# A change to a kernel

A Trainium2 kernel in raw Bass for eight cores. Each change is traced through the code before it is run; then its result is given, and at the end why.

## The inputs

From the reference program:

~~~python
D_MODEL = 2048
BATCH = 4
SEQ = 2048
DEPTH = 2
DEC_BATCH = 128
DEC_SEQ = 8
PAST_LEN = 16384
PAGE_SIZE = 128
D_POOL = D_MODEL // 4
D_SCONV = 3 * D_MODEL // 8
D_CCONV = D_MODEL - D_POOL - D_SCONV
POOL_WINDOWS = (2, 4, 8, 16)
N_POOL_GROUPS = len(POOL_WINDOWS)
POOL_GROUP = D_POOL // N_POOL_GROUPS
POOL_BUF = max(POOL_WINDOWS) - 1
SCONV_K = 3
CCONV_K = 31
FFN_CONV_K = 3
D_FF = 5632
D_IN = D_POOL + 3 * D_SCONV + 2 * D_CCONV
EPS = 1e-6
kernel_name = "hybrid_pool_shortconv_conformer_decoder_step"
def setup_inputs(seed: int = 0) -> dict:
    key = jax.random.key(seed)
    ks = jax.random.split(key, 24)
    f32 = jnp.float32
    nrm = lambda k, shape, s: jax.random.normal(k, shape, f32) * s
    return {
        "x_prompt": nrm(ks[0], (BATCH, SEQ, D_MODEL), 1.0),
        "x_sample": nrm(ks[1], (DEC_BATCH, DEC_SEQ, D_MODEL), 1.0),
        "state_pool": nrm(ks[2], (DEPTH, DEC_BATCH, POOL_BUF, D_POOL), 1.0),
        "state_sconv": nrm(ks[3], (DEPTH, DEC_BATCH, SCONV_K - 1, D_SCONV), 1.0),
        "state_cconv": nrm(ks[4], (DEPTH, DEC_BATCH, CCONV_K - 1, D_CCONV), 0.5),
        "state_ffn": nrm(ks[5], (DEPTH, DEC_BATCH, FFN_CONV_K - 1, 2 * D_FF), 1.0),
        "norm1_g": 1.0 + nrm(ks[6], (DEPTH, D_MODEL), 0.02),
        "w_in": nrm(ks[7], (DEPTH, D_MODEL, D_IN), D_MODEL ** -0.5),
        "pool_w": nrm(ks[8], (DEPTH, N_POOL_GROUPS, POOL_GROUP, POOL_GROUP), POOL_GROUP ** -0.5),
        "pool_scale": 1.0 + nrm(ks[9], (DEPTH, D_POOL), 0.02),
        "sconv_w": nrm(ks[10], (DEPTH, SCONV_K, D_SCONV), SCONV_K ** -0.5),
        "cconv_w": nrm(ks[11], (DEPTH, CCONV_K, D_CCONV), CCONV_K ** -0.5),
        "cconv_b": nrm(ks[12], (DEPTH, D_CCONV), 0.02),
        "cconv_norm_g": 1.0 + nrm(ks[13], (DEPTH, D_CCONV), 0.02),
        "w_out": nrm(ks[14], (DEPTH, D_MODEL, D_MODEL), D_MODEL ** -0.5),
        "norm2_g": 1.0 + nrm(ks[15], (DEPTH, D_MODEL), 0.02),
        "w_up": nrm(ks[16], (DEPTH, D_MODEL, 2 * D_FF), D_MODEL ** -0.5),
        "ffn_conv_w": nrm(ks[17], (DEPTH, FFN_CONV_K, 2 * D_FF), FFN_CONV_K ** -0.5),
        "w_down": nrm(ks[18], (DEPTH, D_FF, D_MODEL), D_FF ** -0.5),
        "final_norm_g": 1.0 + nrm(ks[19], (D_MODEL,), 0.02),
    }
~~~

## The kernel

This version passes the check below. Parts that the changes do not touch are left out, as marked.

~~~python
from contextlib import ExitStack
import numpy as np
import concourse.bass as bass
import concourse.mybir as mybir
from concourse.bass_utils import run_bass_kernel_spmd
F32 = mybir.dt.float32
BF16 = mybir.dt.bfloat16
AF = mybir.ActivationFunctionType
ALU = mybir.AluOpType
MUL, ADD, SUB = ALU.mult, ALU.add, ALU.subtract
AX = mybir.AxisListType
D = 2048
DEPTH = 2
SEQ = 2048
D_POOL, D_SC, D_CC = 512, 768, 768
D_FF = 5632
D_IN = 4352
HC = 586
# ... lines 19 to 23 left out
PLAIN = range(40, 44)
DOWNS = [[(0, 20), (20, 24)], [(0, 20), (20, 20)]]
GROUPS = (0, 1, 2, 3, 4, 10, 5, 6, 7, 8, 9)
WORKED = [*UPS[0], *PLAIN, *UPS[1]]
ENDING = WORKED[-1]
F_ROW, NF_ROW = 40, 4
NP = 1072
NS = 128
T = NP + NS
KEEP = 30
W = T - KEEP
LO_GLU, LO_SHORT, LO_POOL = (0, 30), (27, 30), (15, 30)
LO = 30
# ... lines 37 to 77 left out
        taps = np.zeros((32, D_CC), np.float32)
        taps[:31] = inp["cconv_w"][l]
        taps = taps.reshape(8, 4, 6, 4, 32).transpose(1, 4, 2, 0, 3)
# ... lines 81 to 87 left out
    def hit(self, *key):
        self.n += self.step
        self.seen[key] = self.n
        return self.sem, self.step
    def at(self, *key):
        if self.book is None:
            return self.sem, self.step
        return self.sem, self.book[self.name][key]
    def last(self):
        return self.sem, self.n
def weight_ring(uses):
    place, holder, p = {}, {}, 0
    for key, nk, freed in uses:
# ... lines 101 to 115 left out
def _emit(nc, book):
    def din(name, shape):
        return nc.dram_tensor(name, list(shape), F32, kind="ExternalInput").ap()
    def dout(name, shape):
        return nc.dram_tensor(name, list(shape), F32, kind="ExternalOutput").ap()
# ... lines 121 to 129 stand in the diff
    ident_d = din("ident", [128, 128])
    fng_d = din("fng", [1, D])
    w_in_d = din("w_in", [DEPTH, D, D_IN])
    pool_w_d = din("pool_w", [DEPTH, 4, 128, 128])
    w_out_d = din("w_out", [DEPTH, D, D])
    w_up_d = din("w_up", [DEPTH, D, 2 * D_FF])
# ... lines 136 to 147 stand in the diff
        return es.enter_context(nc.sbuf_tensor("sb_" + name, shape, dt))
    big = sb("big", [128, 7 * 8 * HC], BF16)
    hR = sb("hR", [128, 16 * T], BF16)
    ws = sb("ws", [128, 4, 1024], BF16)
    mixR = sb("mix", [128, 16 * W], BF16)
# ... lines 153 to 160 left out
    identF = sb("identF", [128, 128], F32)
# ... lines 162 to 170 left out
    first2 = cst[:, 96:98]
    EW = 1206
# ... lines 173 to 186 stand in the diff
    s1, u2 = E[2][:, 0:HC], E[2][:, HC:2 * HC]
    bigF = big[:].bitcast(F32)
# ... lines 189 to 192 left out
    ps_all = es.enter_context(nc.psum_tensor("ps", [128, 4096], F32))
# ... lines 194 to 196 left out
    def sig(name, step=1):
        s = Sig(es.enter_context(nc.semaphore(name)), step, name, book)
        seen[name] = s.seen
        return s
    pe_done = sig("tensor_done")
    act_done = sig("scalar_done")
    dve_done = sig("vector_done")
    ident_in = sig("ident_landed", 16)
    mvec_in = [sig(f"mixer_vectors_landed{k}", 16) for k in range(DEPTH)]
    fvec_in = sig("ffn_vectors_landed", 16)
    cst_in = sig("constants_landed", 16)
    x_in = [sig(f"x_landed{k}", 16) for k in range(16)]
# ... lines 209 to 224 stand in the diff
        o = VOFF[name] + c
# ... lines 226 to 263 left out
    NK = NP - LO
    VT_P, VS = 544, 574
    SHIFT_W = 1070
    S_OFF = [NP - lo for lo in LO_SHORT]
    FS_OFF = NK
    P_OFF, PS_OFF = 15, 15 + NK
# ... lines 270 to 272 left out
    LAST = DEPTH - 1
# ... lines 274 to 278 left out
    pool_after = {2: (3,), 3: (2,), 4: (1, 0)}
    pool_before = {3: 3, 4: 2, 5: 0}
# ... lines 281 to 304 left out
    for l in range(DEPTH):
# ... lines 306 to 320 left out
        for part, units in enumerate(UPS):
# ... lines 322 to 326 left out
            for pr in range(8):
                for c in blocks:
                    freed = ("D", l, part, 2 * pr + 1) if c == blocks[-1] else ("chunk", l, part, 2 * pr + 1, c)
# ... lines 330 to 339 left out
        return (3, 2, 1) if (UPS[part][-1] - f) % 2 == 0 else (0, 1, 2)
# ... lines 341 to 366 stand in the diff
                yield slot(12 + j)[32 * s:32 * s + 32, 0:SHIFT_W], vbf(i)[32 * j:32 * j + 32, s:s + SHIFT_W], (l, i, j, s)
    @block.sync
    def _(sp):
        for dc in range(16):
            if dc in (3, 6):
                kind = "G" if dc == 3 else "A"
                sp.wait_ge(*w_in[place[(kind, 0, 0)][0]].at(kind, 0, 0))
# ... lines 374 to 390 stand in the diff
            sp.dma_start(out=uraw_d[l, n], in_=rawb[n % 4]).then_inc(*raw_out[n % 4].hit(l, n))
        def raw_load(l, n, side):
            before = worked_before(PLAIN[n])
            sp.wait_ge(*dve_done.at("c3", "f", l, (before, side), 2, 1))
            sp.wait_ge(*act_done.at("op", l, before, side))
            sp.wait_ge(*raw_out[(2 * n + side) % 4].at(l, 2 * n + side))
            sp.dma_start(out=E[side][:, 0:W], in_=uraw_d[l, 2 * n + side]).then_inc(*raw_in[side].hit(l, PLAIN[n]))
        def x_load(phase, dc):
            if phase == ("O", 0):
                src = xin_d[dc, :, LO:T]
            else:
                src = xres_d[dc]
# ... lines 403 to 407 left out
        def x_stream(phase, norm):
            for dc in range(16):
# ... lines 410 to 413 left out
                elif 0 < dc < 13:
                    sp.wait_ge(*x_out[dc - 1].last())
                    if norm is not None:
                        sp.wait_ge(*act_done.at("h", norm, dc - 1))
                    x_load(phase, dc + 3)
                if phase[2:] == (0,) and dc in (2, 6, 10):
# ... lines 420 to 447 stand in the diff
            for dc in (9, 10):
                x_load(("O", l), dc)
            if l < LAST:
                sp.wait_ge(*dve_done.at("ev", "O", l, 0))
# ... lines 452 to 479 left out
            else:
                states_out(10)
                sp.wait_ge(*pe_done.at("P4", l, ENDING))
                for dc in range(4):
                    x_load(("D", l, 1), dc)
                sp.wait_ge(*dve_done.at("slot", l, ENDING))
# ... lines 486 to 498 stand in the diff
        for n, (key, src, nk, _freed) in enumerate(loads):
            kind, l, i = key[:3]
# ... lines 501 to 504 left out
            half, before = place[key]
            for ended in before:
                pool.wait_ge(*pe_done.at(*ended))
            dst = wide(half, nk) if kind in "OD" else wr[:, half * 8:half * 8 + nk, :]
# ... lines 509 to 519 left out
    def _(pe):
        held = [None] * 8
# ... lines 522 to 533 left out
        def bank(user, freed):
            k = turn["bank"] % 2
            turn["bank"] += 1
            claim([6 + k], freed)
            bank_of[user] = pC[:, k * 512:k * 512 + 512]
            return bank_of[user]
# ... lines 540 to 548 left out
        def proj(key, lo, gates=None, middle=None):
            half, _ = place[key]
            pe.wait_ge(*w_in[half].at(*key))
            ps = tile(key, (act_done, ("raw",) + key[1:]) if key[0] == "U" else (dve_done, ("ev",) + key))
            blocks = cols_at(T - lo) if key[0] == "A" else thirds(T - lo)
            src = hB if key[0] == "U" else hA[:, :, lo:T]
            for k in range(16):
                if gates is not None:
                    pe.wait_ge(*act_done.at(*gates, k))
                if k == 8 and middle is not None:
                    middle()
                for p0, c0, n in blocks:
                    ins = pe.matmul(ps[:, p0:p0 + n], lhsT=wr[:, half * 8 + k, :], rhs=src[:, k, c0:c0 + n], start=(k == 0), stop=(k == 15))
            ins.then_inc(*pe_done.hit(*key))
        def first_projections():
# ... lines 564 to 566 left out
                tiles.append((place[key][0], tile(key, (dve_done, ("ev",) + key)), thirds(T) if kind == "G" else cols_at(T)))
            for k in range(16):
                pe.wait_ge(*(dve_done if k % 2 else act_done).at("h", 0, k))
                for kind, (half, ps, blocks) in zip("GA", tiles):
                    if k == 0:
                        pe.wait_ge(*w_in[half].at(kind, 0, 0))
                    for p0, c0, n in blocks:
                        ins = pe.matmul(ps[:, p0:p0 + n], lhsT=wr[:, half * 8 + k, :], rhs=hA[:, k, c0:c0 + n], start=(k == 0), stop=(k == 15))
                    if k == 15:
                        ins.then_inc(*pe_done.hit(kind, 0, 0))
        def norm_sums(norm, after, lo):
# ... lines 578 to 583 left out
            tile_of[key] = []
            c0 = 0
            for dst, m in ((b0, 512), (b1, 512), (spare[0], 512 - width), (spare[1], T - lo - 1536 + width)):
                ins = pe.matmul(dst[:, 0:m], lhsT=onesB[:], rhs=fin_n[:, c0:c0 + m], start=True, stop=True)
# ... lines 588 to 605 stand in the diff
                pe.wait_ge(*s.at(l, i))
# ... lines 607 to 609 left out
            for q in range(8):
                for p0, c0, n in blocks:
                    for j in range(4):
                        u = u0 + 4 * q + c0
# ... lines 614 to 625 stand in the diff
            for p0, c0, n in thirds(W):
                ins = pe.matmul(ps[:, p0:p0 + n], lhsT=poolw[:, g, :], rhs=slot(kslot[g])[:, c0:c0 + n], start=True, stop=True)
            ins.then_inc(*pe_done.hit("Q", l, g))
        def product(name, l, f, ps, lhsT, rhs, start):
            for k in range(8):
                for p0, c0 in ((0, 0), (512, HC // 2)):
                    ins = pe.matmul(ps[:, p0:p0 + HC // 2], lhsT=lhsT[:, k, :], rhs=rhs[:, k, c0:c0 + HC // 2],
# ... lines 633 to 666 left out
        def down(l, part, dc, steps, ps=None):
# ... lines 668 to 670 left out
                ps = side_tile(key, dc % 2, (dve_done, ("ev",) + key))
            order = [c + k for c in down_blocks(l, part) for k in range(4)]
            for n in steps:
# ... lines 674 to 680 left out
                for p0, c0, m in thirds(W):
                    ins = pe.matmul(ps[:, p0:p0 + m], lhsT=w, rhs=act_slot(f0 + k)[:, c0:c0 + m],
# ... lines 683 to 685 left out
                elif dc % 2 and k % 4 == 3:
                    ins.then_inc(*pe_done.hit("chunk", l, part, dc, k - 3))
            return ps
        pe.wait_ge(*dve_done.at("ones"))
        for l in range(DEPTH):
            for i in range(6):
# ... lines 692 to 710 stand in the diff
                pe.wait_ge(*dve_done.at("csum", l, 5))
                for p0, c0, n in thirds(W):
                    ins = pe.matmul(ps[:, p0:p0 + n], lhsT=onesB[:], rhs=slot(15)[:, c0:c0 + n], start=True, stop=True)
# ... lines 714 to 725 stand in the diff
                    proj(("B", l, i), LO, middle=lambda: conv31(l, 5))
                elif i in pool_before:
# ... lines 728 to 739 stand in the diff
                key = ("O", l, dc)
# ... lines 741 to 743 left out
                ps = tile(key, (dve_done, ("ev",) + key))
                for j, k in enumerate(out_order):
                    w = wide(place[("O", l, dc // 2, k // 4)][0])[:, k % 4, dc % 2 * 128:dc % 2 * 128 + 128]
                    if dc == 0 and k in mix_gate:
                        s, ev = mix_gate[k]
                        pe.wait_ge(*s.at(*ev))
                    for p0, c0, n in thirds(W):
                        ins = pe.matmul(ps[:, p0:p0 + n], lhsT=w, rhs=slot(kslot[k])[:, c0:c0 + n],
# ... lines 752 to 759 left out
            for part, units in enumerate(UPS):
# ... lines 761 to 773 left out
                down(l, part, 0, (nf - 1,), ps0)
# ... lines 775 to 780 stand in the diff
            for kc in range(16):
                if ti == 0 and kc == 15:
                    pe.wait_ge(*dve_done.at("ev", "D", LAST, 1, 15))
                pe.matmul(ps[0:n, kc * 128:kc * 128 + 128], lhsT=x_tile(("D", LAST, 1), kc)[:, c0:c0 + n], rhs=identF[:], is_transpose=True,
                          start=(kc % 4 == 0), stop=False)
            for k in range(NF_ROW):
                if ti == 0:
                    pe.wait_ge(*wrow_in.at(k))
                    pe.wait_ge(*dve_done.at("slot", LAST, F_ROW + k))
                for db in range(4):
                    ins = pe.matmul(ps[0:n, db * 512:db * 512 + 512], lhsT=act_slot(F_ROW + k)[:, c0:c0 + n], rhs=wrow[:, k, db * 512:db * 512 + 512],
                                    start=False, stop=(k == NF_ROW - 1))
# ... lines 793 to 799 stand in the diff
                act.wait_ge(*dve_done.at("n", norm, c - 2))
            act.activation(out=(total if c == 0 else E[c % 2])[:, 0:n], in_=x[:, 0:n], func=AF.Square).then_inc(*act_done.hit("nsq", norm, c))
            if norm or c % 2 == 0:
                act.activation(out=h, in_=x[:, 0:n], func=AF.Copy, scale=V(gname, c)).then_inc(*act_done.hit("h", norm, c))
        def inverse_root(key, pieces, out, inv_n):
            act.wait_ge(*pe_done.at(*key))
            for src, dst in pieces:
                act.activation(out=dst, in_=src, func=AF.Ln, bias=epsT[:], scale=inv_n).then_inc(*act_done.hit(*key))
            act.wait_ge(*act_done.last())
# ... lines 809 to 841 stand in the diff
            if i > 3:
                act.wait_ge(*dve_done.at("taps", l, i - 1))
            ps = tile_of[("K", l, i)]
# ... lines 845 to 858 left out
        def pool_out(l, g):
            act.wait_ge(*pe_done.at("Q", l, g))
            act.activation(out=by3(slot(kslot[g])), in_=spread(tile_of[("Q", l, g)], W), func=AF.Copy, scale=V("psc", g)).then_inc(*act_done.hit("Q", l, g))
        def first_tap(l, i, kind, dst, ext, s_off, ready, wname, ci):
            act.wait_ge(*dve_done.at(*ready))
# ... lines 864 to 870 stand in the diff
        def first_sums(l, part, f):
# ... lines 872 to 889 left out
        def old_state(l, f, side):
# ... lines 891 to 893 left out
            before = worked_before(f)
            if before is not None:
                act.wait_ge(*dve_done.at("c3", "f", l, (before, side), 2, 1))
# ... lines 897 to 904 stand in the diff
            if before is not None:
                act.wait_ge(*dve_done.at("slot", l, before))
# ... lines 907 to 925 left out
        for l in range(DEPTH):
# ... lines 927 to 944 stand in the diff
                    act.wait_ge(*pe_done.at("K", l, i - 1))
                for dst, src, key in shifts(1, l, i):
                    act.dma_start(out=dst, in_=src).then_inc(*shifted[1].hit(*(key[:2] if key[2:] == (3, 3) else key)))
# ... lines 948 to 961 stand in the diff
                    pool_out(l, pool_before[i])
                if i == 0:
# ... lines 964 to 980 stand in the diff
                    act.wait_ge(*x_out[dc].at("D", l - 1, 1))
            for dc in range(16):
                act.wait_ge(*dve_done.at("ev", "O", l, dc))
# ... lines 984 to 1028 left out
        for ti, (_c, n, _d, _r) in enumerate(rows_y):
# ... lines 1030 to 1041 left out
    def _(v):
# ... lines 1043 to 1060 left out
            v.tensor_tensor(out=by3(x), in0=spread(tile_of[key], W), in1=by3(x), op=ADD).then_inc(*dve_done.hit("ev", *key))
# ... lines 1062 to 1137 left out
        for l in range(DEPTH):
# ... lines 1139 to 1144 left out
            def taps(i, part):
                room, parts = tap_room(i)
                t0, t1 = parts[part]
                n = t1 - t0
# ... lines 1149 to 1155 stand in the diff
                v.tensor_tensor(out=prod, in0=windows(E[i % 2], VS + t0 * 16, n), in1=tap_weights(i, t0, n), op=MUL).then_inc(*dve_done.hit())
                v.wait_ge(*dve_done.last())
                if part == 0:
                    v.tensor_reduce(out=dst, in_=prod.rearrange("p t n -> p n t"), op=ADD, axis=AX.X).then_inc(*dve_done.hit())
# ... lines 1160 to 1167 left out
            def conv_sum(i):
                v.wait_ge(*act_done.at("csq", l, i))
                v.wait_ge(*dve_done.last())
                v.tensor_tensor(out=slot(15) if i == 5 else tb1, in0=tb1, in1=E[2][:, 0:W], op=ADD).then_inc(*dve_done.hit("csum", l, i))
            def norm_in(i):
                if i == 0:
                    v.wait_ge(*act_done.at("R", "csum", l))
                v.scalar_tensor_tensor(out=ccf(i), in0=ccf(i), scalar=V("cg", i), in1=tb1, op0=MUL, op1=MUL).then_inc(*dve_done.hit("cn", l, i))
# ... lines 1176 to 1188 stand in the diff
                    m = 368 - (2 * sh - 1) * 16
                    v.wait_ge(*dve_done.last())
                    v.tensor_tensor(out=nxt[:, sh:PS_OFF], in0=cur[:, sh:PS_OFF], in1=cur[:, 0:PS_OFF - sh], op=ADD).then_inc(*dve_done.hit())
                    v.tensor_tensor(out=nxt[:, PS_OFF:PS_OFF + m], in0=cur[:, PS_OFF:PS_OFF + m],
                                    in1=cur[:, PS_OFF + sh * 16:PS_OFF + sh * 16 + m], op=ADD).then_inc(*dve_done.hit())
# ... lines 1194 to 1200 left out
                v.tensor_tensor(out=d[:, FIRST - LO:FIRST - LO + 16], in0=f16b, in1=E0[:, p0:p0 + 16], op=SUB).then_inc(*dve_done.hit("pd", l, g))
# ... lines 1202 to 1208 left out
            for i in range(6):
# ... lines 1210 to 1213 left out
                if i > 0:
                    parts = len(tap_room(i - 1)[1])
                    tap_matrices(i - 1)
                    for part in range(parts // 2):
                        taps(i - 1, part)
                v.wait_ge(*act_done.at("sg", l, i))
                v.tensor_tensor(out=tb0[:, 0:n], in0=tb0[:, 0:n], in1=R0[:, lg:T], op=MUL).then_inc(*dve_done.hit())
# ... lines 1221 to 1227 stand in the diff
                t0 = NP - 30 - lg
                v.tensor_tensor(out=Eb[:, VT_P:VT_P + n - t0], in0=ps[:, t0:n], in1=tb0[:, t0:n], op=MUL).then_inc(*dve_done.hit("ev", "A", l, i))
                if i > 0:
                    for part in range(parts // 2, parts):
# ... lines 1232 to 1234 left out
            for i in range(6):
# ... lines 1236 to 1240 left out
                v.wait_ge(*dve_done.last())
                v.tensor_tensor(out=tb0[:, 0:n], in0=tb0[:, 0:n], in1=R0[:, ls:T], op=MUL).then_inc(*dve_done.hit())
                if i == 0:
                    tap_matrices(5)
                    conv_sum(4)
# ... lines 1246 to 1258 stand in the diff
                conv3(tb0, "s", l, i, Eb, S_OFF[l], "sw", i)
                v.tensor_tensor(out=tb0[:, 0:W], in0=tb0[:, 0:W], in1=R0[:, LO:T], op=MUL).then_inc(*dve_done.hit())
                if i == 0:
                    taps(5, 0)
# ... lines 1263 to 1267 left out
                v.tensor_tensor(out=by3(slot(kslot[4 + i])), in0=spread(tile_of[("B", l, i)], W), in1=by3(tb0[:, 0:W]), op=MUL).then_inc(*dve_done.hit("ev", "B", l, i))
                if i == 0:
                    taps(5, 2)
                    taps(5, 3)
                if i == 2:
# ... lines 1273 to 1286 stand in the diff
            v.wait_ge(*act_done.at("R", "S", 2 * l + 1))
# ... lines 1288 to 1317 left out
                        v.tensor_tensor(out=E[side][:, 0:W], in0=E[side][:, 0:W], in1=R0[:, LO:T], op=MUL).then_inc(*dve_done.hit("ev", "U", l, f, side))
# ... lines 1319 to 1322 left out
        for ti, (_c, n, _d, _r) in enumerate(rows_y):
# ... lines 1324 to 1326 left out
    es.close()
# ... lines 1328 to 1333 stand in the diff
    return a.reshape(11, 128, 2, 4, 34).transpose(4, 2, 0, 3, 1).reshape(34, 2 * D_FF)
def _unjmajor(a, R):
    return np.ascontiguousarray(np.transpose(a.reshape(R, 16, a.shape[-1])[::-1], (1, 0, 2)))
def kernel(**inp):
    inp = {k: np.asarray(v) for k, v in inp.items()}
# ... lines 1339 to 1342 left out
    ident = np.eye(128, dtype=np.float32)
    in_maps = []
    for c in range(NCORES):
        b, half = c // 2, c % 2
        sl = slice(16 * c, 16 * c + 16)
# ... lines 1348 to 1357 left out
        cst[:, 64:96] = np.tile(np.eye(32, dtype=np.float32), (4, 1))
# ... lines 1359 to 1367 stand in the diff
            "fng": np.asarray(inp["final_norm_g"], np.float32).reshape(1, D),
            "ident": ident,
            "w_in": inp["w_in"],
            "pool_w": inp["pool_w"],
# ... lines 1372 to 1377 left out
    R = res.results
    B = 4
    y_prompt = np.zeros((B, SEQ, D), np.float32)
    y_sample = np.zeros((128, 8, D), np.float32)
    new_pool_p = np.zeros((DEPTH, B, 15, D_POOL), np.float32)
    new_sconv_p = np.zeros((DEPTH, B, 2, D_SC), np.float32)
    new_cconv_p = np.zeros((DEPTH, B, 30, D_CC), np.float32)
    new_ffn_p = np.zeros((DEPTH, B, 2, 2 * D_FF), np.float32)
    new_pool_s = np.zeros((DEPTH, 128, 15, D_POOL), np.float32)
    new_sconv_s = np.zeros((DEPTH, 128, 2, D_SC), np.float32)
    new_cconv_s = np.zeros((DEPTH, 128, 30, D_CC), np.float32)
    new_ffn_s = np.zeros((DEPTH, 128, 2, 2 * D_FF), np.float32)
    for c in range(NCORES):
        b, half = c // 2, c % 2
        r = R[c]
        sl = slice(16 * c, 16 * c + 16)
        if half == 0:
            y_prompt[b, 0:NY] = r["yp"]
# ... lines 1396 to 1410 stand in the diff
~~~

## The check

Each version is built for the chip and then run in the instruction-level simulator with its race detector on. The run must end, and the outputs must be finite and agree with the reference within bounds. A version can fail by a data race, a semaphore race, a deadlock, NaN or inf, wrong values, a read of memory that it has not written, or a refusal by the build. The simulator fills memory that was never written with NaN and refuses most reads of bytes that still belong to an earlier tile. The race detector takes semaphore waits and drains, with what follows from them, as order. Queue order serves between TensorE's matmuls and transposes, except in the row-tile case below; on another engine it does not order a compute instruction's write after an earlier compute instruction's read, whatever the distance. It also counts as data races, when nothing orders them, two engines on one PSUM bank and 32-partition quadrant, reads included; two matmuls from different row tiles of one tiling mode into one bank and quadrant; and two Pool instructions in which different Q7 cores both read or both write the same 16 partitions, the cores being counted from each operand's start partition. A wait on an engine's compute instruction covers its earlier compute instructions. Most reads of SBUF or PSUM bytes last written under another tensor's name are refused, padding included.

## Change 1, to the kernel above

~~~diff
--- before.py
+++ after.py
@@ -121,9 +121,9 @@
     xin_d = din("xT", [16, 128, T])
     xres_d = nc.dram_tensor("xres", [16, 128, W], F32, kind="Internal").ap()
     uraw_d = nc.dram_tensor("uraw", [DEPTH, 8, 128, W], F32, kind="Internal").ap()
-    stp_d = din("st_pool", [DEPTH, 240, D_POOL])
-    sts_d = din("st_sconv", [DEPTH, 32, D_SC])
-    stc_d = din("st_cconv", [DEPTH, 480, D_CC])
+    stp_d = din("st_pool", [DEPTH, 4, 128, 240])
+    sts_d = din("st_sconv", [DEPTH, 6, 128, 32])
+    stc_d = din("st_cconv", [DEPTH, 6, 128, 480])
     stf_d = din("st_ffn", [DEPTH, 11, 128, 256])
     vecs_d = din("vecs", [DEPTH, 128, NV])
     cst_d = din("cst", [128, 98])
@@ -136,12 +136,9 @@
     w_down_d = din("w_down", [DEPTH, D_FF, D])
     yp_d = dout("yp", [NY, D])
     ys_d = dout("ys", [NS, D])
-    o_pool_p = dout("o_pool_p", [DEPTH, 15, D_POOL])
-    o_sconv_p = dout("o_sconv_p", [DEPTH, 2, D_SC])
-    o_cconv_p = dout("o_cconv_p", [DEPTH, 30, D_CC])
-    o_pool_s = dout("o_pool_s", [DEPTH, 240, D_POOL])
-    o_sconv_s = dout("o_sconv_s", [DEPTH, 32, D_SC])
-    o_cconv_s = dout("o_cconv_s", [DEPTH, 480, D_CC])
+    o_pool = dout("o_pool", [DEPTH, 4, 128, 255])
+    o_sconv = dout("o_sconv", [DEPTH, 6, 128, 34])
+    o_cconv = dout("o_cconv", [DEPTH, 6, 128, 510])
     o_ffn = dout("o_ffn", [DEPTH, 11, 128, 8 * 34])
     es = ExitStack()
     def sb(name, shape, dt):
@@ -173,14 +170,12 @@
     PW = 1425
     TB0, TB1 = 3 * EW, 3 * EW + T
     OX = TB1 + W
-    ar = sb("ar", [128, OX + 1024], F32)
+    ar = sb("ar", [128, OX + 784], F32)
     E = [ar[:, k * EW:(k + 1) * EW] for k in range(3)]
     tb0 = ar[:, TB0:TB0 + T]
     tb1 = ar[:, TB1:TB1 + W]
     PB = [ar[:, k * PW:(k + 1) * PW] for k in range(3)]
     f16b = ar[:, 3 * PW:3 * PW + 16]
-    stg = [ar[:, OX + 128 * k:OX + 128 * k + 128] for k in range(4)]
-    tailb = [ar[:, OX + 512 + 128 * k:OX + 640 + 128 * k] for k in range(2)]
     stX = [ar[:, OX + 256 * k:OX + 256 * k + 256].rearrange("p (a b) -> p a b", b=32) for k in range(2)]
     oS = ar[:, OX + 512:OX + 784].rearrange("p (a b) -> p a b", b=34)
     fin_n = E[2].bitcast(BF16)
@@ -209,16 +204,19 @@
     x_out = [sig(f"x_stored{k}", 16) for k in range(16)]
     w_in = [sig(f"weights_landed{k}", 16) for k in range(NHALF)]
     pw_in = sig("pool_weights_landed", 16)
-    st_in = [sig(f"state_landed{k}", 16) for k in range(4)]
+    cs_in = [sig(f"conv_state_landed{k}", 16) for k in range(2)]
+    ss_in = [sig(f"short_state_landed{k}", 16) for k in range(2)]
+    ps_in = sig("pool_state_landed", 16)
     fst_in = [sig(f"ffn_state_landed{k}", 16) for k in range(2)]
     raw_out = [sig(f"plain_chunk_stored{k}", 16) for k in range(4)]
     raw_in = [sig(f"plain_chunk_landed{k}", 16) for k in range(2)]
     shifted = [sig(f"shifted_copies_landed{k}", 16) for k in range(2)]
     wrow_in = sig("row_weights_landed", 16)
     fng_in = sig("final_gain_landed", 16)
-    tail_out = [sig(f"tail_stored{k}", 16) for k in range(2)]
+    cs_out = [sig(f"conv_state_stored{k}", 16) for k in range(2)]
+    ss_out = [sig(f"short_state_stored{k}", 16) for k in range(2)]
+    ps_out = sig("pool_state_stored", 16)
     fs_out = sig("ffn_state_stored", 16)
-    shift_out = sig("old_states_stored", 16)
     y_out = [sig(f"y_stored{k}", 16) for k in range(3)]
     block = es.enter_context(nc.Block())
     def V(name, c=0, n=1):
@@ -341,26 +339,7 @@
     def worked_before(f):
         n = WORKED.index(f)
         return WORKED[n - 1] if n else None
-    def state_rows(n):
-        return [(r, min(120, n - r)) for r in range(0, n, 120)]
-    def state_source(key):
-        kind, l, i = key
-        src, n = {"cs": (stc_d, 480), "ss": (sts_d, 32), "ps": (stp_d, 240)}[kind]
-        return n, src[l, :, i * 128:(i + 1) * 128]
-    stage_of, held, n_st = {}, [None] * 4, 0
-    for l in range(DEPTH):
-        order = [("cs", l, i) for i in range(6)]
-        for i in range(6):
-            order.append(("ss", l, i))
-            order += [("ps", l, g) for g in pool_after.get(i, ())]
-        for key in order:
-            at = []
-            for _r in state_rows(state_source(key)[0]):
-                at.append((n_st % 4, held[n_st % 4]))
-                held[n_st % 4] = key
-                n_st += 1
-            stage_of[key] = at
-    tile_of, bank_of, tails_end = {}, {}, {}
+    tile_of, bank_of = {}, {}
     def shifts(q, l, i):
         for j in (2 * q, 2 * q + 1):
             for s in range(4):
@@ -374,17 +353,35 @@
             if dc == 15:
                 sp.wait_ge(*act_done.at("h", 0, 0))
             sp.dma_start(out=x_start(dc), in_=xin_d[dc]).then_inc(*x_in[dc].hit("start"))
-        def state(key):
-            rows, src = state_source(key)
-            for (k, before), (r0, n) in zip(stage_of[key], state_rows(rows)):
-                if before is not None:
-                    sp.wait_ge(*pe_done.at(*before))
-                    if before[1] < key[1]:
-                        sp.wait_ge(*act_done.at("fst", before[1], ENDING, 1))
-                sp.dma_start(out=stg[k][0:n, :], in_=src[r0:r0 + n, :]).then_inc(*st_in[k].hit(*key, r0))
+        def conv_state(l, i):
+            if i < 2:
+                sp.wait_ge(*dve_done.at("E", l))
+            else:
+                sp.wait_ge(*dve_done.at("taps", l, i - 2))
+                sp.wait_ge(*cs_out[i % 2].at(l, i - 2))
+            sp.dma_start(out=E[i % 2][:, VS + NS:VS + NS + 480], in_=stc_d[l, i]).then_inc(*cs_in[i % 2].hit(l, i))
+        def short_state(l, i):
+            if i < 2:
+                sp.wait_ge(*dve_done.at("taps", l, 4 + i))
+                sp.wait_ge(*cs_out[i].at(l, 4 + i))
+            elif i == 2:
+                sp.wait_ge(*dve_done.at("c3", "s", l, 0, 2, 1))
+            else:
+                sp.wait_ge(*dve_done.at("pd", l, pool_before[i]))
+                sp.wait_ge(*ps_out.at(l, pool_before[i]))
+            sp.dma_start(out=E[i % 2][:, S_OFF[l] + NS:S_OFF[l] + NS + 32], in_=sts_d[l, i]).then_inc(*ss_in[i % 2].hit(l, i))
+        def pool_state(l, i, g):
+            if g == 0:
+                sp.wait_ge(*dve_done.at("pd", l, 1))
+                sp.wait_ge(*ps_out.at(l, 1))
+            else:
+                sp.wait_ge(*dve_done.at("pz", l, i))
+            sp.dma_start(out=PB[0][:, PS_OFF + NS:PS_OFF + NS + 240], in_=stp_d[l, g]).then_inc(*ps_in.hit(l, g))
         def ffn_states(l, n):
             if n >= 2:
                 sp.wait_ge(*act_done.at("fst", l, 4 * GROUPS[n - 2] + 3, 1))
+            elif l > 0:
+                sp.wait_ge(*act_done.at("fst", l - 1, 4 * GROUPS[10 - n] + 3, 1))
             sp.dma_start(out=stX[n % 2], in_=stf_d[l, GROUPS[n]].rearrange("p (a b) -> p a b", b=32)).then_inc(*fst_in[n % 2].hit(l, GROUPS[n]))
         def raw_store(l, n):
             sp.wait_ge(*act_done.at("raw", l, PLAIN[n // 2], n % 2))
@@ -420,28 +417,28 @@
                     for side in range(2):
                         raw_load(phase[1], dc // 4 + 1, side)
         for l in range(DEPTH):
-            state(("cs", l, 0))
+            conv_state(l, 0)
+            conv_state(l, 1)
             if l > 0:
                 sp.wait_ge(*dve_done.at("slot", l - 1, ENDING))
             sp.dma_start(out=vecs[:, NVM:NV], in_=vecs_d[l, :, NVM:NV]).then_inc(*fvec_in.hit(l))
             for i in range(6):
-                state(("cs", l, i + 1) if i < 5 else ("ss", l, 0))
                 sp.wait_ge(*dve_done.at("v", l, i))
                 if i > 0:
                     sp.wait_ge(*pe_done.at("K", l, i - 1))
                 for dst, src, key in shifts(0, l, i):
                     sp.dma_start(out=dst, in_=src).then_inc(*shifted[0].hit(*(key[:2] if key[2:] == (1, 3) else key)))
+                if 0 < i < 5:
+                    conv_state(l, i + 1)
             for i in range(6):
-                if i > 0:
-                    state(("ss", l, i))
-                for g in pool_after.get(i, ()):
-                    state(("ps", l, g))
+                short_state(l, i)
                 if i == 0 and l > 0:
                     for dc in range(12, 16):
                         sp.wait_ge(*x_out[dc].last())
                 for dc in range(2 * i, min(2 * i + 2, 9)):
                     x_load(("O", l), dc)
-            sp.wait_ge(*pe_done.at("ss", l, 5))
+                for g in pool_after.get(i, ()):
+                    pool_state(l, i, g)
             ffn_states(l, 0)
             ffn_states(l, 1)
             sp.wait_ge(*pe_done.at("B", l, 5))
@@ -486,13 +483,11 @@
                 for dc in range(4, 16):
                     sp.wait_ge(*dve_done.at("ev", "D", l, 1, dc - 4))
                     x_load(("D", l, 1), dc)
-            sp.dma_start(out=o_pool_s[l, 8 * 16:15 * 16, :], in_=stp_d[l, 0:7 * 16, :]).then_inc(*shift_out.hit("p", l))
-            sp.dma_start(out=o_cconv_s[l, 8 * 16:30 * 16, :], in_=stc_d[l, 0:22 * 16, :]).then_inc(*shift_out.hit("c", l))
         sp.dma_start(out=gfin, in_=fng_d.broadcast_to([128, D])).then_inc(*fng_in.hit("fng"))
         for ti, (_c, n, dst, r0) in enumerate(rows_y):
             sp.wait_ge(*dve_done.at("y", ti))
             sp.dma_start(out=dst[r0:r0 + n, :], in_=ybuf[ti % 3][0:n, :]).then_inc(*y_out[ti % 3].hit(ti))
-        for s in (*tail_out, fs_out, shift_out, *y_out):
+        for s in (*cs_out, *ss_out, ps_out, fs_out, *y_out):
             sp.wait_ge(*s.last())
     @block.gpsimd
     def _(pool):
@@ -588,18 +583,6 @@
                 tile_of[key].append((dst[:, 0:m], c0, m))
                 c0 += m
             ins.then_inc(*pe_done.hit(*key))
-        def state_T(key):
-            rows, _ = state_source(key)
-            ps = bank(key, (act_done, key))
-            for (k, _), (r0, n) in zip(stage_of[key], state_rows(rows)):
-                pe.wait_ge(*st_in[k].at(*key, r0))
-                ins = pe.transpose(out=ps[:, r0:r0 + n], in_=stg[k][0:n, :], identity=identF[0:n, 0:n])
-            ins.then_inc(*pe_done.hit(*key))
-        def tails(key, parts):
-            pe.wait_ge(*dve_done.at(*key))
-            for w, src, n in parts:
-                ps = bank(("tail", w) + key, (act_done, ("tail", w) + key))
-                pe.transpose(out=ps[0:n, 0:128], in_=src, identity=identF[:]).then_inc(*pe_done.hit("tail", w, *key))
         def conv31(l, i):
             ps = (between if i == 5 else tile)(("K", l, i), (act_done, ("K", l, i)))
             for s in shifted:
@@ -614,12 +597,6 @@
                         ins = pe.matmul(ps[32 * j:32 * j + 32, p0:p0 + n], lhsT=tapm[:, 4 * q + j, :], rhs=slot(12 + j)[:, u:u + n],
                                         start=(q == 0), stop=(q == 7))
             ins.then_inc(*pe_done.hit("K", l, i))
-        def glu_tails(l, i):
-            tails(("ev", "A", l, i), [(0, E[i % 2][:, VT_P:VT_P + 30], 30), (1, E[i % 2][:, VS:VS + 128], 128)])
-        def sconv_tails(l, i):
-            tails(("ev", "H", l, i), [(0, E[i % 2][:, S_OFF[l] - 2:S_OFF[l] + 32], 34)])
-        def pool_tails(l, g):
-            tails(("ev", "P", l, g), [(0, PB[0][:, PS_OFF - 15:PS_OFF], 15), (1, PB[0][:, PS_OFF:PS_OFF + 128], 128)])
         def pool_product(l, g):
             pe.wait_ge(*dve_done.at("pd", l, g))
             ps = between(("Q", l, g), (act_done, ("Q", l, g)))
@@ -692,19 +669,12 @@
                 if i == 0 and l == 0:
                     first_projections()
                     norm_sums(0, ("G", 0, 0), 0)
-                    pe.wait_ge(*ident_in.at("ident"))
-                    state_T(("cs", l, i))
                     continue
                 proj(("G", l, i), LO_GLU[l], ("h", 2 * l) if i == 0 else None)
                 if i == 0:
                     norm_sums(2 * l, ("G", l, 0), LO_GLU[l])
+                proj(("A", l, i), LO_GLU[l])
                 if i > 0:
-                    state_T(("cs", l, i))
-                proj(("A", l, i), LO_GLU[l])
-                if i == 0:
-                    state_T(("cs", l, i))
-                else:
-                    glu_tails(l, i - 1)
                     conv31(l, i - 1)
             def norm_sum():
                 ps = between(("csum", l), (act_done, ("csum", l)))
@@ -714,12 +684,7 @@
                 ins.then_inc(*pe_done.hit("csum", l))
             for i in range(6):
                 proj(("C", l, i), LO_SHORT[l], middle=norm_sum if i == 2 else None)
-                if i == 0:
-                    glu_tails(l, 5)
-                if i in pool_before:
-                    pool_tails(l, pool_before[i])
                 proj(("H", l, i), LO_SHORT[l], middle=(lambda: pool_product(l, 1)) if i == 5 else None)
-                state_T(("ss", l, i))
                 if i == 3:
                     pe.wait_ge(*pw_in.at(l))
                 if i == 0:
@@ -728,12 +693,8 @@
                     proj(("B", l, i), LO, middle=lambda: pool_product(l, pool_before[i]))
                 else:
                     proj(("B", l, i), LO)
-                sconv_tails(l, i)
                 for g in pool_after.get(i, ()):
                     proj(("P", l, g), LO_POOL[l])
-                    state_T(("ps", l, g))
-                    if g == 0:
-                        pool_tails(l, 1)
             mix_gate = {15: (act_done, ("cn", l, 5)), 0: (act_done, ("Q", l, 0)), 9: (dve_done, ("ev", "B", l, 5))}
             mix_gate[10] = (act_done, ("cn", l, 5))
             for dc in range(16):
@@ -775,6 +736,7 @@
                 down(l, part, 1, (nf - 1,), ps1)
                 for dc in range(2, 16):
                     down(l, part, dc, range(nf))
+        pe.wait_ge(*ident_in.at("ident"))
         for ti, (c0, n, _d, _r) in enumerate(rows_y):
             ps = pRow[ti % 2]
             claim(range(4 * (ti % 2), 4 * (ti % 2) + 4), (dve_done, ("y", ti)))
@@ -793,7 +755,6 @@
             ins.then_inc(*pe_done.hit("row", ti))
     @block.scalar
     def _(act):
-        tail_n = [0]
         def x_done(norm, c, gname, x, h, total):
             n = W if norm else T
             if c > 2:
@@ -809,33 +770,17 @@
             act.activation(out=out, in_=out, func=AF.Exp, scale=-0.5).then_inc(*act_done.hit("R", *key))
         def norm_root(norm, lo):
             inverse_root(("S", norm), [(src, R0[:, lo + c0:lo + c0 + n]) for src, c0, n in tile_of[("S", norm)]], R0[:, lo:T], 1.0 / D)
-        def state_copy(key, dst, freed):
-            act.wait_ge(*pe_done.at(*key))
-            act.wait_ge(*dve_done.at(*freed))
-            act.activation(out=dst, in_=bank_of[key][:, 0:state_source(key)[0]], func=AF.Copy).then_inc(*act_done.hit(*key))
-        def cs_copy(l, i):
-            state_copy(("cs", l, i), E[i % 2][:, VS + NS:VS + NS + 480], ("taps", l, i - 2) if i > 1 else ("E", l))
-        def tails(key, parts):
-            for w, n, dst in parts:
-                b = tail_n[0] % 2
-                tail_n[0] += 1
-                act.wait_ge(*pe_done.at("tail", w, *key))
-                if tail_out[b].n:
-                    act.wait_ge(*tail_out[b].last())
-                act.activation(out=tailb[b][0:n, :], in_=bank_of[("tail", w) + key][0:n, 0:128], func=AF.Copy).then_inc(*act_done.hit("tail", w, *key))
-                act.wait_ge(*act_done.last())
-                r = 0
-                for d in dst:
-                    act.dma_start(out=d, in_=tailb[b][r:r + d.shape[0], :]).then_inc(*tail_out[b].hit(w, r, *key))
-                    r += d.shape[0]
-        def glu_tails(l, i):
-            tails(("ev", "A", l, i), [(0, 30, [o_cconv_p[l, :, i * 128:(i + 1) * 128]]),
-                                      (1, 128, [o_cconv_s[l, 0:8 * 16, i * 128:(i + 1) * 128]])])
-        def sconv_tails(l, i):
-            tails(("ev", "H", l, i), [(0, 34, [o_sconv_p[l, :, i * 128:(i + 1) * 128], o_sconv_s[l, :, i * 128:(i + 1) * 128]])])
-        def pool_tails(l, g):
-            tails(("ev", "P", l, g), [(0, 15, [o_pool_p[l, :, g * 128:(g + 1) * 128]]),
-                                      (1, 128, [o_pool_s[l, 0:8 * 16, g * 128:(g + 1) * 128]])])
+        def conv_state_out(l, i):
+            act.wait_ge(*cs_in[i % 2].at(l, i))
+            act.wait_ge(*dve_done.at("ev", "A", l, i))
+            act.dma_start(out=o_cconv[l, i], in_=E[i % 2][:, VT_P:VS + 480]).then_inc(*cs_out[i % 2].hit(l, i))
+        def short_state_out(l, i):
+            act.wait_ge(*dve_done.at("ev", "H", l, i))
+            act.dma_start(out=o_sconv[l, i], in_=E[i % 2][:, S_OFF[l] - 2:S_OFF[l] + 32]).then_inc(*ss_out[i % 2].hit(l, i))
+        def pool_state_out(l, g):
+            act.wait_ge(*ps_in.at(l, g))
+            act.wait_ge(*dve_done.at("ev", "P", l, g))
+            act.dma_start(out=o_pool[l, g], in_=PB[0][:, PS_OFF - 15:PS_OFF + 240]).then_inc(*ps_out.hit(l, g))
         def conv_out(l, i):
             act.wait_ge(*pe_done.at("K", l, i))
             c = LO - KEEP
@@ -864,7 +809,7 @@
             lo, e0 = conv_start(kind, l)
             act.activation(out=dst[:, lo:NK], in_=ext[:, e0:e0 + NK - lo], func=AF.Copy, scale=V((wname, 0), ci)).then_inc(*act_done.hit("t0", kind, l, i, 0))
             if kind == "s":
-                act.wait_ge(*act_done.at("ss", l, i))
+                act.wait_ge(*ss_in[i % 2].at(l, i))
             act.activation(out=dst[:, NK:W], in_=ext[:, s_off + 32:s_off + 32 + NS], func=AF.Copy, scale=V((wname, 0), ci)).then_inc(*act_done.hit("t0", kind, l, i, 1))
         def quarter(name, l, f, ps, dst):
             act.activation(out=by2(dst), in_=two(ps), func=AF.Copy).then_inc(*act_done.hit(name, l, f))
@@ -897,8 +842,10 @@
             act.activation(out=E[side][:, FS_OFF + NS:FS_OFF + NS + 32], in_=stX[n % 2][:, ch, :], func=AF.Copy).then_inc(*act_done.hit("fst", l, f, side))
         def new_state(l, f, side):
             if f % 4 == 0 and side == 0:
-                for t in (tails_end[l] if f == 0 else [fs_out.at(l, GROUPS[GROUPS.index(f // 4) - 1])]):
-                    act.wait_ge(*t)
+                if f:
+                    act.wait_ge(*fs_out.at(l, GROUPS[GROUPS.index(f // 4) - 1]))
+                elif l > 0:
+                    act.wait_ge(*fs_out.at(l - 1, GROUPS[-1]))
             act.activation(out=oS[:, side * 4 + f % 4, :], in_=E[side][:, FS_OFF - 2:FS_OFF + 32], func=AF.Copy).then_inc(*act_done.hit("op", l, f, side))
         def ffn_tap(l, f, side):
             before = worked_before(f)
@@ -927,18 +874,12 @@
             for i in range(6):
                 if i == 0:
                     norm_root(2 * l, LO_GLU[l])
-                if i > 0:
-                    cs_copy(l, i)
                 act.wait_ge(*dve_done.at("ev", "G", l, i))
                 act.activation(out=tb0[:, 0:T - LO_GLU[l]], in_=tb0[:, 0:T - LO_GLU[l]], func=AF.Sigmoid).then_inc(*act_done.hit("sg", l, i))
-                if i == 0:
-                    cs_copy(l, i)
-                if i == 1 and l > 0:
-                    act.wait_ge(*fs_out.at(l - 1, GROUPS[-1]))
                 if i > 1:
                     conv_square(l, i - 2)
                 if i > 0:
-                    glu_tails(l, i - 1)
+                    conv_state_out(l, i - 1)
                     conv_out(l, i - 1)
                 act.wait_ge(*dve_done.at("v", l, i))
                 if i > 0:
@@ -948,14 +889,11 @@
             for i in range(6):
                 if i == 0:
                     conv_square(l, 4)
-                    glu_tails(l, 5)
-                if i in pool_before:
-                    pool_tails(l, pool_before[i])
+                    conv_state_out(l, 5)
                 if i == 5:
                     pool_out(l, 1)
-                state_copy(("ss", l, i), E[i % 2][:, S_OFF[l] + NS:S_OFF[l] + NS + 32],
-                           ("taps", l, 4) if i == 0 else ("taps", l, 5) if i == 1 else ("c3", "s", l, 0, 2, 1) if i == 2 else ("pd", l, pool_before[i]))
                 first_tap(l, i, "s", tb0, E[i % 2], S_OFF[l], ("ev", "H", l, i), "sw", i)
+                short_state_out(l, i)
                 if i == 0:
                     conv_out(l, 5)
                 if i in pool_before:
@@ -964,17 +902,13 @@
                     conv_square(l, 5)
                 if i == 1:
                     act.wait_ge(*dve_done.at("csum", l, 5))
-                sconv_tails(l, i)
                 if i == 1:
                     inverse_root(("csum", l), [(spread(tile_of[("csum", l)], W), by3(tb1))], tb1, 1.0 / D_CC)
                 if i == 2:
                     for c in range(6):
                         norm_out(l, c)
                 for g in pool_after.get(i, ()):
-                    state_copy(("ps", l, g), PB[0][:, PS_OFF + NS:PS_OFF + NS + 240], ("pz", l, i) if g else ("pd", l, 1))
-                    if g == 0:
-                        pool_tails(l, 1)
-            tails_end[l] = [t.last() for t in tail_out]
+                    pool_state_out(l, g)
             act.wait_ge(*fvec_in.at(l))
             if l > 0:
                 for dc in range(12, 16):
@@ -1149,7 +1083,7 @@
                 prod = room[:, 0:n * NS].rearrange("p (t n) -> p t n", t=n)
                 dst = ccf(i)[:, NP - KEEP:W]
                 if part == 0:
-                    v.wait_ge(*act_done.at("cs", l, i))
+                    v.wait_ge(*cs_in[i % 2].at(l, i))
                     if i == 5:
                         v.wait_ge(*pe_done.at("K", l, 5))
                 v.wait_ge(*dve_done.last())
@@ -1176,13 +1110,13 @@
             def pool_mix(g):
                 v.wait_ge(*pe_done.at("P", l, g))
                 if g == 0:
-                    v.wait_ge(*pe_done.at("tail", 1, "ev", "P", l, 1))
+                    v.wait_ge(*ps_out.at(l, 1))
                 v.wait_ge(*dve_done.last())
                 E0, E1, E2 = PB
                 n = T - lp
                 first = P_OFF + W - n
                 v.tensor_tensor(out=by3(E0[:, first:first + n]), in0=spread(tile_of[("P", l, g)], n), in1=by3(R0[:, lp:T]), op=MUL).then_inc(*dve_done.hit("ev", "P", l, g))
-                v.wait_ge(*act_done.at("ps", l, g))
+                v.wait_ge(*ps_in.at(l, g))
                 cur, sh, step = E0, 1, 0
                 while sh < KWIN[g]:
                     nxt = (E1, E2)[step % 2]
@@ -1221,7 +1155,7 @@
                 v.wait_ge(*dve_done.last())
                 v.wait_ge(*pe_done.at("A", l, i))
                 if i > 1:
-                    v.wait_ge(*pe_done.at("tail", 1, "ev", "A", l, i - 2))
+                    v.wait_ge(*cs_out[i % 2].at(l, i - 2))
                 ps = tile_of[("A", l, i)]
                 Eb = E[i % 2]
                 v.tensor_tensor(out=vbf(i)[:, lg:NP], in0=ps[:, 0:NP - lg], in1=tb0[:, 0:NP - lg], op=MUL).then_inc(*dve_done.hit("v", l, i))
@@ -1246,13 +1180,13 @@
                 v.wait_ge(*dve_done.last())
                 v.wait_ge(*pe_done.at("H", l, i))
                 if i == 0:
-                    v.wait_ge(*pe_done.at("tail", 1, "ev", "A", l, 4))
+                    v.wait_ge(*cs_out[0].at(l, 4))
                     v.wait_ge(*pe_done.at("K", l, 4))
                 if i == 1:
-                    v.wait_ge(*pe_done.at("tail", 1, "ev", "A", l, 5))
+                    v.wait_ge(*cs_out[1].at(l, 5))
                     v.wait_ge(*pe_done.at("K", l, 5))
                 if i > 1:
-                    v.wait_ge(*pe_done.at("tail", 0, "ev", "H", l, i - 2))
+                    v.wait_ge(*ss_out[i % 2].at(l, i - 2))
                 v.tensor_tensor(out=by3(Eb[:, 0:n]), in0=spread(tile_of[("H", l, i)], n), in1=by3(tb0[:, 0:n]), op=MUL).then_inc(*dve_done.hit("ev", "H", l, i))
                 if i == 1:
                     conv_sum(5)
@@ -1273,14 +1207,14 @@
                     for k in range(6):
                         norm_in(k)
                 if i in pool_after:
-                    v.wait_ge(*pe_done.at("tail", 0, "ev", "H", l, i))
+                    v.wait_ge(*ss_out[i % 2].at(l, i))
                     v.wait_ge(*dve_done.last())
                     for k in range(3):
                         v.memset(PB[k][:, 0:16], 0.0).then_inc(*dve_done.hit("pz", l, i))
                     for g in pool_after[i]:
                         pool_mix(g)
                     g = pool_after[i][-1]
-                    v.wait_ge(*pe_done.at("tail", 1, "ev", "P", l, g))
+                    v.wait_ge(*ps_out.at(l, g))
             for dc in range(16):
                 x_add(("O", l), dc, 2 * l + 1)
             v.wait_ge(*fvec_in.at(l))
@@ -1328,6 +1262,10 @@
     return seen
 def _jmajor(a):
     return np.ascontiguousarray(np.transpose(a[:, ::-1], (1, 0, 2))).reshape(a.shape[1] * a.shape[0], a.shape[2])
+def _columns(a):
+    return np.ascontiguousarray(a.T).reshape(a.shape[1] // 128, 128, a.shape[0])
+def _rows(a):
+    return a.reshape(a.shape[0] * 128, a.shape[2]).T
 def _by_feature(a):
     return np.ascontiguousarray(a.reshape(32, 2, 11, 4, 128).transpose(2, 4, 1, 3, 0)).reshape(11, 128, 256)
 def _by_row(a):
@@ -1359,9 +1297,9 @@
         cst[:, 96:98] = float(half)
         m = {
             "xT": np.ascontiguousarray(x.T).reshape(16, 128, T),
-            "st_pool": np.stack([_jmajor(inp["state_pool"][l, sl]) for l in range(DEPTH)]),
-            "st_sconv": np.stack([_jmajor(inp["state_sconv"][l, sl]) for l in range(DEPTH)]),
-            "st_cconv": np.stack([_jmajor(inp["state_cconv"][l, sl]) for l in range(DEPTH)]),
+            "st_pool": np.stack([_columns(_jmajor(inp["state_pool"][l, sl])) for l in range(DEPTH)]),
+            "st_sconv": np.stack([_columns(_jmajor(inp["state_sconv"][l, sl])) for l in range(DEPTH)]),
+            "st_cconv": np.stack([_columns(_jmajor(inp["state_cconv"][l, sl])) for l in range(DEPTH)]),
             "st_ffn": np.stack([_by_feature(_jmajor(inp["state_ffn"][l, sl])) for l in range(DEPTH)]),
             "vecs": vecs,
             "cst": cst,
@@ -1396,15 +1334,15 @@
         else:
             y_prompt[b, NY:SEQ] = r["yp"][2 * NY - SEQ:]
             for l in range(DEPTH):
-                new_pool_p[l, b] = r["o_pool_p"][l]
-                new_sconv_p[l, b] = r["o_sconv_p"][l]
-                new_cconv_p[l, b] = r["o_cconv_p"][l]
+                new_pool_p[l, b] = _rows(r["o_pool"][l])[0:15]
+                new_sconv_p[l, b] = _rows(r["o_sconv"][l])[0:2]
+                new_cconv_p[l, b] = _rows(r["o_cconv"][l])[0:30]
                 new_ffn_p[l, b] = _by_row(r["o_ffn"][l])[0:2]
         y_sample[sl] = _unjmajor(r["ys"], 8)
         for l in range(DEPTH):
-            new_pool_s[l, sl] = _unjmajor(r["o_pool_s"][l], 15)
-            new_sconv_s[l, sl] = _unjmajor(r["o_sconv_s"][l], 2)
-            new_cconv_s[l, sl] = _unjmajor(r["o_cconv_s"][l], 30)
+            new_pool_s[l, sl] = _unjmajor(_rows(r["o_pool"][l])[15:], 15)
+            new_sconv_s[l, sl] = _unjmajor(_rows(r["o_sconv"][l])[2:], 2)
+            new_cconv_s[l, sl] = _unjmajor(_rows(r["o_cconv"][l])[30:], 30)
             new_ffn_s[l, sl] = _unjmajor(_by_row(r["o_ffn"][l])[2:], 2)
     return (y_prompt, y_sample, new_pool_p, new_sconv_p, new_cconv_p, new_ffn_p,
             new_pool_s, new_sconv_s, new_cconv_s, new_ffn_s)
~~~

### Trace

1. Diff, hunk by hunk.
- Inputs `stp_d`, `sts_d`, `stc_d` become feature-major. Outputs merge into `o_pool` [.,4,128,255], `o_sconv` [.,6,128,34], `o_cconv` [.,6,128,510].
- `ar` shrinks to `OX + 784`; `stg` and `tailb` go.
- `st_in`, `tail_out`, `shift_out` are replaced by `cs_in/ss_in/ps_in` and `cs_out/ss_out/ps_out`.
- SP gains `conv_state`, `short_state`, `pool_state`, DMAs straight into E and PB[0]. `ffn_states` gets a cross-layer wait.
- PE loses `state_T` and all tails; the `identF` wait moves to the end.
- ACT loses the state copies and tails and gains three output DMAs from E and PB[0]. The `oS` reuse wait is rewritten.
- DVE waits on PE "tail" events become waits on `cs_out`, `ss_out`, `ps_out`.
- Host: `_columns`, `_rows`, new slices.

2. Bounds. EW = 1206 and PW = 1425. NK = 1072 − 30 = 1042, PS_OFF = 1057, S_OFF = 1043 (layer 0) and 1040 (layer 1). `conv_state` writes 574+128 = 702 to 1182. `short_state` writes up to 1043+128+32 = 1203. `pool_state` ends at 1057+128+240 = 1425. Each fits. `oS` ends at OX+784, the new size of `ar`.

3. Layout. The conv output is columns 544:1054, 510 wide: 30 prompt columns, then 128 new, then the first 352 old ones. The earlier code put stc rows 0:352 at rows 128:480, the same content. Pool: 15 + 240 = 255, with 112 old. Short: 34. `_columns` makes (C/128, 128, rows) and `_rows` undoes it. Values agree.

4. conv_state, first trips. For i = 0, 1 it waits `("E", l)`, the event `cs_copy` used; its defining line is left out. For i = 2, SP issues it in its i = 1 trip after `taps(l,0)` and `cs_out[0].at(l,0)`. DVE finishes taps(l,0) in its i = 1 trip, and ACT issues that output in its own i = 1 trip. Is there a cycle? taps(l,0) needs `cs_in[0].at(l,0)`, issued before the loop, so none. DVE's "ev A" write covers 544 to 702, touching the DMA range without overlap. Before overwriting that window for i = 2, DVE waits `cs_out[i % 2].at(l, i - 2)`.

5. conv_state, last trip. conv_state(l,5) is issued at SP i = 4 after taps(l,3), which DVE does in i = 4. taps(5, ·) consumes it in the second loop. DVE waits `cs_out[0].at(l,4)` and `cs_out[1].at(l,5)` before "ev H" 0 and 1.

6. short_state. Trips 0 and 1 wait for taps(l,4+i) and `cs_out[i]`. Trip 2 waits `c3 s l 0 2 1`; could it overwrite what ss_out(l,0) reads? That output reads columns 1041:1075 and the load writes 1171:1203, so the ranges are disjoint. Trips 3 to 5 wait "pd" and `ps_out`, whose PB views overlap E.

7. pool_state. Group 3 waits `pz(l,2)`, group 2 `pz(l,3)`, group 1 `pz(l,4)`, group 0 pd(l,1) and ps_out(l,1). DVE's group 0 also waits `ps_out.at(l,1)` before rewriting PB[0]. ACT issues output 1 before output 0. No cycle is seen.

8. Semaphores. On cs_in[0], load (l,2) is issued after cs_out(l,0), which ACT issued after waiting cs_in(l,0). On ss_in[0], load 2 follows c3, which follows ACT's first tap, which waited ss_in(l,0). Increments on one semaphore are thus serialised at these places.

9. Removed waits. The old DVE line before the pool memsets was `pe_done.at("tail", 0, "ev", "H", l, i)`. A wait on a PE instruction covers earlier PE instructions, so at i = 2 it also covered PE's read of the (l,1) tail in E[1]. The new line is `v.wait_ge(*ss_out[i % 2].at(l, i))`, at i = 2 `ss_out[0]` only. Output (l,1) is a DMA counted on `ss_out[1]`. Is anything in flight from E[1]?

10. Addresses, layer 0. ss_out(l,1) reads E[1][:, 1041:1075], which in `ar` is 1206+1041 = 2247 to 2281. PB[1] starts at 1425, so those bytes are PB[1] columns 822 to 856. In DVE's i = 2 trip `pool_mix(3)` takes `nxt = E1`, i.e. PB[1], and writes `nxt[:, sh:PS_OFF]`, with sh = 1 columns 1 to 1057. That is a write over the DMA's source. Layer 1 reads 1038:1072, inside the same span.

11. Does another wait order them? The waits on ss_out[1].at(l,1) are searched: DVE's `if i > 1: v.wait_ge(*ss_out[i % 2].at(l, i - 2))` reaches ss_out[1].at(l,1) only at i = 3, after the i = 2 pool work. At i = 2 it waits ss_out[0].at(l,0). SP names ss_out only in the closing `s.last()` loop. ACT never waits it. Left-out lines are unchanged and cannot name this new semaphore. `ps_in.at(l,3)` comes through SP, whose earlier waits do not include it.

12. Could ACT's queue order serve, (l,1) being issued before (l,2)? The Trainium skill's DMA page says completion is not FIFO per issuing engine, and that the completion semaphore is the ordering available. So ss_out[0] reaching (l,2) says nothing about ss_out[1]. The write after read stays unordered.

13. The other pool trips: at i = 3 DVE has waited ss_out[1](l,1), ss_out[0](l,2) and ss_out[1](l,3). At i = 4, ss_out[0](l,4) is waited and (l,3) already was. Only i = 2 is open, in both layers.

14. FFN buffers. ffn_states(1,0) waits fst for GROUPS[10], slot 0; n = 1 waits GROUPS[9], slot 1; parities match. `oS` at l = 1 waits fs_out of the last group. `identF` is waited before the final transposes.

15. Weighing. Shapes, values and wait cycles hold on the printed lines. The fault is the DMA read of E[1] by short_state_out(l,1) against DVE's PB[1] write in pool_mix(3), unordered on every schedule and met first in layer 0. A race detector that goes by semaphore waits should report it, whatever the timing. The forecast is a data race.

Verdict before the run: it fails with a data race (chance of passing: 6 in 100).

### Result

The version failed with a data race.

~~~text
RaceCondition: Single-core race (core 0)
WRITE(sb_ar) without proper synchronization with prior op READ(sb_ar) that updates short_state_stored1 to 48, but this WRITE only waited on short_state_stored1 >= 32. The prior op is SDMA packets on HWDGE queue of Activation (qActDynamicHW) engines 0,1,2,3,4,5,6,7,8,9,10,11,12,13,14,15 (#66 on engine 0).
Prior Instruction I-24579 : ACT DMACopy out=[dt.float32@o_sconv_set+21760:[[34, 128], [1, 34]]] in=[dt.float32@sb_ar_set+2249:[[6772, 128], [1, 34]]] queue=qActDynamicHW mode=Copy oob_is_err=True cce_op=AluOpType.bypass single_packet=False ant_dge_precooked=True  update:S[short_state_stored1]+=16
Current Instruction I-24587 : ACT Activation out=[dt.float32@sb_ar_set+1206:[[6772, 128], [1, 1170]]] in=[dt.float32@sb_hR_set+7260:[[9600, 128], [1, 1170]], 0, 1, 0] func=ActivationFunctionType.Square  update:S[scalar_done]++1
~~~

## Trying a fix

The reader is `short_state_out(0, 5)`. Its output offset 21760 is 5 * 128 * 34. Its source starts at 1206 + 1072 - 27 - 2 = 2249. The counts 16, 32, 48 on `short_state_stored1` are trips 1, 3, 5. The writer is `x_done`'s Square into `E[1]`, columns 1206 to 2375. The change made the tail a DMA read, but DVE's last wait there is for trip 3 (32), and nothing waits for trip 5. Step 11's store (0, 1) is a different one: ACT's later store (0, 2) writes after that read on each shared ring, and DVE waits for it. ACT must wait for trip 5 before the norm reuses `E[1]`. Stores (l, 4) and pool stores are already waited for by DVE. A wait after the mixer loop serves both layers.

~~~diff
--- before.py
+++ after.py
@@ -910,4 +910,5 @@
                 for g in pool_after.get(i, ()):
                     pool_state_out(l, g)
+            act.wait_ge(*ss_out[1].at(l, 5))
             act.wait_ge(*fvec_in.at(l))
             if l > 0:
~~~

ACT now sees `short_state_stored1` reach 48 in layer 0 and 96 in layer 1 before any Square writes `E[1]`, and it has issued the store already, so the wait cannot form a cycle. It also places layer 1's increments after layer 0's. The risk is a later fault that the first one hid, in the FFN buffers or layer 1, where some lines are left out. The printed waits there look sufficient, so a pass is likelier. Chance of passing: 80 in 100.

The patched version passed the check.

The run confirms that the wait for `ss_out[1].at(l, 5)` closes the race in both layers; the patched version was not run on a chip. It cures the fault. It also holds the Square for c = 0, which writes `total`. "ACT must wait" is too strong: a DVE wait before its first `"ev", "O"` event would serve, since ACT waits for that event.

## Why change 1 failed

The deciding rule is from the Trainium skill's DMA page: issuing a DMA does not mean that its read has ended; a wait for its completion semaphore, or for that of a later DMA on the same rings, shows that it has.

Before the change ACT waited for PE's tail transposes in `sconv_tails`, and a PE transpose, not a DMA, read E[1]. A chip has no such order either, so new_sconv could take overwritten values; the long output projection should make that unlikely, though no chip run is shown.

The trace in hindsight. The forecast of a data race was right, but by a wrong cause: steps 9 to 12 blame output (l,1) against `pool_mix(3)`.

Step 12, "says nothing about ss_out[1]", is false: both DMAs span 128 partitions on 16 engines of one queue, and a later one's completion means that the earlier one finished reading. The patched version adds no wait there. Step 15's "unordered on every schedule" falls too.

Step 13, "Only i = 2 is open", is false: i = 2 is closed by that later completion, and the open output is (l,5), issued after the last pool trip.

Step 2's "1043 (layer 0) and 1040" should be 1045 and 1042, and the load ends at 1205. Step 6's ranges are 1043:1077 and 1173:1205. Step 10's are 2249 to 2283, PB[1] columns 824 to 858, and for layer 1 1040:1074.

To carry over. When a compute read of a reused buffer becomes a DMA read, check that the last trip's read is known to have ended before the next phase writes there. For any trip, a wait for its own completion shows this, and so does a wait for a later DMA on the same queue and the same engines.
